# A change to a kernel

A Trainium2 kernel in raw Bass. Each change is traced through the code before it is run; then its result is given, and at the end why.

## The inputs

From the reference program:

~~~python
D_MODEL = 2048
BATCH = 1
SEQ = 256
DEPTH = 1
MEM_LEN = 256
CHUNK = 64
EPS = 1e-6
GLA_HEADS = 4
GLA_DK = D_MODEL // 16
GLA_DV = D_MODEL // 8
GLA_QK = GLA_HEADS * GLA_DK
GLA_V = GLA_HEADS * GLA_DV
GLA_RANK = 16
GLA_TAU = 16.0
GDN_HEADS = 8
GDN_DK = D_MODEL // 16
GDN_DV = D_MODEL // 16
GDN_QK = GDN_HEADS * GDN_DK
GDN_V = GDN_HEADS * GDN_DV
CONV_W = 4
XA_HEADS = 4
XA_DH = D_MODEL // 8
XA_W = XA_HEADS * XA_DH
N_BRANCH = 3
D_FF = ((8 * D_MODEL // 3 + 255) // 256) * 256
IN_SIZES = (GLA_QK, GLA_QK, GLA_V, GLA_RANK, GLA_V,
            2 * GDN_QK + GDN_V, GDN_HEADS, GDN_HEADS, GDN_V,
            XA_W, N_BRANCH * D_MODEL)
W_IN_COLS = sum(IN_SIZES)
kernel_name = "hybrid_gla_gdn_memxattn_macaron"
_drawn_inputs = setup_inputs
def setup_inputs(seed: int = 0) -> dict:
    key = jax.random.key(seed)
    ks = iter(list(jax.random.split(key, 40)))
    L = DEPTH
    def dense(shape, fan_in):
        return jax.random.normal(next(ks), shape, jnp.float32) * (fan_in ** -0.5)
    def gain(n):
        return 1.0 + 0.02 * jax.random.normal(next(ks), (L, n), jnp.float32)
    x = jax.random.normal(next(ks), (BATCH, SEQ, D_MODEL), jnp.float32)
    mem = jax.random.normal(next(ks), (BATCH, MEM_LEN, D_MODEL), jnp.float32)
    dt = jnp.exp(jax.random.uniform(next(ks), (L, GDN_HEADS), jnp.float32,
                                    jnp.log(1e-3), jnp.log(1e-1)))
    gdn_dt_bias = dt + jnp.log(-jnp.expm1(-dt))
    gdn_a_log = jnp.log(jax.random.uniform(next(ks), (L, GDN_HEADS), jnp.float32, 1.0, 16.0))
    return {
        "x": x,
        "mem": mem,
        "n_ffn1_pre": gain(D_MODEL),
        "w_ffn1_gu": dense((L, D_MODEL, 2 * D_FF), D_MODEL),
        "w_ffn1_down": dense((L, D_FF, D_MODEL), D_FF),
        "n_ffn1_post": gain(D_MODEL),
        "n_mix_pre": gain(D_MODEL),
        "w_in": dense((L, D_MODEL, W_IN_COLS), D_MODEL),
        "gla_w_lr2": dense((L, GLA_RANK, GLA_QK), GLA_RANK),
        "gla_b_lr": 0.1 * jax.random.normal(next(ks), (L, GLA_QK), jnp.float32),
        "gla_norm": gain(GLA_DV),
        "gdn_conv": dense((L, CONV_W, 2 * GDN_QK + GDN_V), CONV_W),
        "gdn_a_log": gdn_a_log,
        "gdn_dt_bias": gdn_dt_bias,
        "gdn_norm": gain(GDN_DV),
        "mem_norm": gain(D_MODEL),
        "w_mem_kv": dense((L, D_MODEL, 2 * XA_W), D_MODEL),
        "w_up_gla": dense((L, GLA_V, D_MODEL), GLA_V),
        "w_up_gdn": dense((L, GDN_V, D_MODEL), GDN_V),
        "w_up_xa": dense((L, XA_W, D_MODEL), XA_W),
        "w_out": dense((L, D_MODEL, D_MODEL), D_MODEL),
        "n_mix_post": gain(D_MODEL),
        "n_ffn2_pre": gain(D_MODEL),
        "w_ffn2_gu": dense((L, D_MODEL, 2 * D_FF), D_MODEL),
        "w_ffn2_down": dense((L, D_FF, D_MODEL), D_FF),
        "n_ffn2_post": gain(D_MODEL),
    }
def setup_inputs(seed=0):
    import zlib
    import numpy as np
    out = dict(_drawn_inputs(seed))
    spreads = {}
    factors = {'n_ffn1_pre': 2.868,
     'n_ffn1_post': 4.085,
     'gla_norm': 132.684,
     'gdn_norm': 132.445,
     'mem_norm': 29.717,
     'n_mix_post': 3.944,
     'n_ffn2_pre': 18.825,
     'n_ffn2_post': 93.76,
     'gla_b_lr': 2.807}
    for name, (base, spread) in spreads.items():
        noise = np.random.default_rng([zlib.crc32(name.encode()), seed]).standard_normal(out[name].shape)
        drawn = base * np.exp(spread * noise) if base else spread * noise
        out[name] = __import__('jax').numpy.asarray(drawn.astype(out[name].dtype))
    for name, factor in factors.items():
        out[name] = (out[name] * factor).astype(out[name].dtype)
    return out
~~~

## The kernel

This version passes the check below. Parts that the changes do not touch are left out, as marked.

~~~python
import math
import concourse.bass as bass
from concourse import mybir
from contextlib import ExitStack
D = 2048
SEQ = 256
P = 128
NT = SEQ // P
D_FF = ((8 * D // 3 + 255) // 256) * 256
CW = 512
UK = 2
RING = 4
RAW = 2 * RING
LOOK = RING
EPS = 1e-6
GLA_H, GLA_DK, GLA_DV = 4, D // 16, D // 8
# ... lines 17 to 19 left out
GLA_QK, GLA_V, RANK = GLA_H * GLA_DK, GLA_H * GLA_DV, 16
# ... lines 21 to 38 left out
KT_F = D_FF // P
KT_O = GLA_V // P
U_D, U_F, U_O = KT_D // UK, KT_F // UK, KT_O // UK
# ... lines 42 to 48 left out
UB, QB = {}, {}
# ... lines 50 to 66 left out
T_X, T_U, T_M3, T_H2 = 0, 4, 8, 9
R_X, R_MEM, R_D1, R_H1, R_OUT, R_H2, R_D2 = range(7)
LOADED = 48
NORMS = [(R_X, None), (R_MEM, None), (R_D1, None), (R_H1, None), (R_OUT, 0), (R_OUT, 1), (R_H2, None), (R_D2, 0), (R_D2, 1)]
# ... lines 71 to 77 stand in the diff
        "pe_once": ("small_done", "small_rows", "lrT_done", "gsum_done"),
        "dve_once": ("wsm_lo", "beta", "a_bias", "softplus_sum", "logdecay", "g_hi", "g_lo", "g_out", "g_rest", "neg_beta", "eye")}
ACT_GROUP = ("qexp_ready", "dec_ready", "xq_ready", "sq_ready", "sq_hi", "rn_log", "rn_ready", "xa_exp",
             "kb_ready", "probT_ready", "xa_hi", "gqk_ready", "lsl_ready", "bias_c", "gxe_ready", "wT_ready", "attx_ready",
             "state_ready", "gsq_ready", "osq_ready", "gln", "oln", "grn_ready", "orn_ready")
LOG_SCALE = -0.5 * math.log(GDN_D)
def hybrid_layer(nc, a, out, h_dram, mk_dram, mv_dram):
# ... lines 85 to 91 left out
    with ExitStack() as ctx:
        def sb(name, shape, dt=fp32):
            return ctx.enter_context(nc.sbuf_tensor(name, shape, dt))
        def overlay(*groups):
            made = {}
            most, size = 0, {fp32: 4, f32r: 4, mybir.dt.bfloat16: 2}
            for group in groups:
                total = 0
                with ExitStack() as c:
                    for name, shape, dt in group:
                        made[name] = c.enter_context(nc.sbuf_tensor(name, shape, dt))
                        n = size[dt]
                        for s in shape[1:]:
                            n *= s
                        total += -(-n // 32) * 32
                most = max(most, total)
            sb("held_" + groups[0][0][0], [P, most // 4])
            return made
        sems = {}
        def sem(name):
            if name not in sems:
                sems[name] = ctx.enter_context(nc.semaphore(name))
            return sems[name]
# ... lines 115 to 122 left out
        whi = sb("whi", [P, RING, UK, CW], f32r)
        ov = overlay([("raw", [P, RAW, UK, CW], fp32)], [("wlo", [P, RAW, UK, CW], f32r)])
        raw, wlo = ov["raw"], ov["wlo"]
        ov = overlay(
            [("act_hi", [P, KT_F, SEQ], f32r), ("act_lo", [P, KT_F, SEQ], f32r)],
            [("u_hi", [P, KT_D, SEQ], f32r), ("u_lo", [P, KT_D, SEQ], f32r),
             ("o_hi", [P, 3, KT_O, SEQ], f32r), ("o_lo", [P, 3, KT_O, SEQ], f32r),
             ("msum", [P, NT, CW], fp32), ("mtmp", [P, NT, CW], fp32)],
            [("below", [P, 2 * KT_D, SEQ], fp32), ("mkn", [P, NT, CW], fp32), ("mvn", [P, NT, CW], fp32),
             ("mkT", [P, 4, SEQ], fp32), ("wsm", [P, KT_D, 32], fp32), ("wsm2", [P, KT_D, 64], f32r),
             ("small_T", [64, SEQ], fp32)],
# ... lines 134 to 141 stand in the diff
        mkn, mvn, mkT, wsm, wsm2 = (ov[k] for k in ("mkn", "mvn", "mkT", "wsm", "wsm2"))
        wsmh, wsml = wsm2[:, :, 0:32], wsm2[:, :, 32:64]
        small_T, vec, convn, post_a = ov["small_T"], ov["vec"], ov["convn"], ov["post_a"]
        res_mix, post_mix = ov["res_mix"], ov["post_mix"]
        U4 = [P, 4, P]
        ov = overlay(
# ... lines 148 to 158 left out
            [("res_ffn2", [P, NT, D], fp32), ("post_ffn2", [P, D], fp32)])
        zbh, zbl, sqh, sql = (ov[k] for k in ("zbh", "zbl", "sqh", "sql"))
        x_hi, x_lo = ov["x_hi"], ov["x_lo"]
        m_turned, m_swapped = ov["m_turned"][:, :], ov["m_swapped"][:, :]
        block_res, block_post = (None, res_mix, ov["res_ffn2"]), (None, post_mix, ov["post_ffn2"])
        sq, decT, dec, zb, kbn, kend, qe = (ov[k] for k in ("sq", "decT", "dec", "zb", "kbn", "kend", "qe"))
        zg, gqk, cb, xqT, ge, gq = (ov[k] for k in ("zg", "gqk", "cb", "xqT", "ge", "gq"))
        att, rg, mkh, mvh = (ov[k] for k in ("att", "rg", "mkh", "mvh"))
        attx = cb[:, 0, :]
        pairs, att0, att1 = att[:, 0, :, :], att[:, 1, 0, :], att[:, 1, 1, :]
        own = xqT[:, 0, :].rearrange("p (t n) -> p t n", n=P)
        ov = overlay(
            [("nat", [P, NT, D], fp32), ("res", [P, 2, NT, CW], fp32)],
            [("pr", [P, 4, NT, CW], fp32), ("yr", [P, 10, SEQ], fp32)],
# ... lines 173 to 185 stand in the diff
            return v[:, 2 * SEVEN_AT[0]:2 * SEVEN_AT[0] + N7 * step, :].rearrange("p (s k) n -> p s k n", k=step)[:, :, 0:UK, :]
        def gate_t(t):
            return nat[:, t, 0:CW]
        def up_t(t):
            return nat[:, t, CW:2 * CW]
# ... lines 191 to 223 left out
        blk = sb("blk", [P, 6, P], mybir.dt.bfloat16)
# ... lines 225 to 240 left out
        rsw = sb("rsw", [P, 7, NT])
        rs = sb("rs", [P, 7, NT])
        bias_c = sb("bias_c", [P, 1])
        mx = sb("mx", [P, 4, NT])
# ... lines 245 to 252 stand in the diff
            return mix[:, b, :].rearrange("p (u n) -> p u n", n=P)
        def m2(b):
            return mix[:, b, :].rearrange("p (u n) -> p u n", n=SEQ)
        def units(w):
            return w.rearrange("(u k p) n -> u p k n", k=UK, p=P)
# ... lines 258 to 266 left out
        hi_ready, lo_ready, unit_used = sem("hi_ready"), sem("lo_ready"), sem("unit_used")
        raw_full = [sem(f"raw_full{s}") for s in range(RAW)]
        acc_out = [sem("acc_out0"), sem("acc_out1")]
# ... lines 270 to 272 left out
        def at(base, i, per, j):
            return base + i * per + j
        def per_chunk(f, i, per, j):
            return at((f * (N_GU - 1) - 1) * per, i, per, j)
        def sevens(f, i, s, per, j):
            return at((f * (N_GU - 1) - 1) * N7 * per, i, N7 * per, s * per + j)
# ... lines 279 to 285 left out
        def swap_act(n):
            nc.gpsimd.wait_ge(sem("act_turned"), n + 1)
            nc.gpsimd.wait_ge(sem("act_lo"), n + 1)
            swap_quarters(swapped, turned, sem("act_swapped"))
# ... lines 290 to 305 left out
        def _(sp):
            def load(n, j, pieces):
                s = j % RAW
                if not isinstance(n, int) or n >= RAW:
                    sp.wait_ge(unit_used, n - RAW + 1)
                col, left = 0, LOADED
                for src in pieces:
# ... lines 313 to 315 left out
                    sp.dma_start(raw[:, s, :, col:col + w], src).then_inc(raw_full[s], inc)
# ... lines 317 to 404 left out
        def _(pl):
# ... lines 406 to 452 left out
            def rsqrt(k, half=False, t=None):
# ... lines 454 to 457 left out
                pl.tensor_scalar(rsw[:, k, ts], ssum[:, k, ts], f / D, f * EPS, ALU.mult, ALU.add).then_inc(sem("norm_mean"), 1)
# ... lines 459 to 470 left out
            def fetch_block(b, post):
                pl.dma_start(block_post[b][:, :], post.broadcast_to([P, D])).then_inc(sem("post_in"), 16)
# ... lines 473 to 506 left out
            pl.dma_start(wsm[:, :, 0:RANK], w_all[:, :, IN_LR:IN_LR + RANK]).then_inc(sem("small_in"), 16)
            pl.dma_start(wsm[:, :, RANK:32], w_all[:, :, IN_B:IN_B + 2 * GDN_H]).then_inc(sem("small_in"), 16)
# ... lines 509 to 525 left out
            for g in range(NG):
# ... lines 527 to 542 left out
                pl.tensor_tensor(zg4, zg4, dnorm[:, :].unsqueeze(1).broadcast_to([P, 4, P]), ALU.mult).then_inc(sem("zg_ready"), 1)
# ... lines 544 to 559 left out
                for i in range(BLOCK - 1):
# ... lines 561 to 564 left out
                    pl.tensor_tensor(xcol[:, :, i + 1:], xcol[:, :, i + 1:], term[:, :, i + 1:], ALU.subtract).then_inc(sem("substituted"), 1)
# ... lines 566 to 583 left out
        def _(pe):
            def unit(n, j, hi, lo, k0, par, first, last, before):
                s, l = j % RING, j % RAW
                pe.wait_ge(lo_ready, n + 1)
# ... lines 588 to 602 left out
            def front(f, q):
                n0, tq = UB[f"gu{f + 1}"], (T_X, T_H2)[f]
                if f == 1:
                    pe.wait_ge(acc_out[0], q)
                for t in range(NT):
                    for j in range(SKEW):
                        if t == 0:
                            pe.wait_ge(lo_ready, n0 + j + 1)
# ... lines 611 to 623 left out
            def back(n0, j0, count, hi, lo, par, after=None):
                for t in range(NT):
                    for j in range(count - SKEW, count):
                        if t == 0:
                            pe.wait_ge(lo_ready, n0 + j + 1)
# ... lines 629 to 648 left out
            def gu(f, i, first):
# ... lines 650 to 661 left out
                for half in range(2):
                    chunk(at(base, i, 2 * U_D, half * U_D), half * U_D, U_D, x_hi, x_lo, half, q + i, between,
# ... lines 664 to 668 left out
            def quads(f, i):
                base, qa = UB[f"gu{f + 1}"], QB[f"gu{f + 1}"] // 2
                freed = {(0, 0): (sem("gate_row"), at(f * N_GU, i, 1, 0)), (0, 1): (acc_out[0], qa + i),
                         (1, 0): (sem("up_row"), at(f * N_GU, i, 1, 0)), (1, 1): (acc_out[1], qa + i)}
                def eight(q):
                    for c in range(2):
                        j = 2 * q + c
                        pe.wait_ge(lo_ready, at(base, i, 2 * U_D, j) + 1)
                        for t in range(NT):
                            if q == 0:
                                pe.wait_ge(*freed[c, t])
                            for k in range(UK):
                                rows, cols = UK * q + k, slice(t * P, (t + 1) * P)
                                ins = products(acc[:, c, t, :], (x_hi[:, rows, cols], x_lo[:, rows, cols]),
                                               (whi[:, j % RING, k, :], wlo[:, j % RAW, k, :]),
                                               q == 0 and k == 0, q == QUADS - 1 and k == UK - 1)
                            if q == QUADS - 1 and t == 0:
                                ins.then_inc(sem("row_done"), 1)
                        ins.then_inc(unit_used, 1)
                def seven(q, s):
# ... lines 689 to 695 stand in the diff
                        pe.wait_ge(sem("side_lo"), f + 1)
                        if f == 0:
                            pe.wait_ge(sem("vecT_ready"), 3)
                    pe.wait_ge(lo_ready, at(base, i, 2 * U_D, g) + 1)
                    products(mix[:, 0, :], x(0, TOP), w(g, 0), first, last)
                    products(acc[:, 0, 0, :], x(1, TOP), w(g, 1), False, False).then_inc(unit_used, 1)
                    pe.wait_ge(lo_ready, at(base, i, 2 * U_D, u) + 1)
                    products(mix[:, 3, :], extra(1), w(u, 0), first, last)
                    products(acc[:, 1, 0, :], extra(2), w(u, 1), False, False).then_inc(unit_used, 1)
                    pe.wait_ge(sem("sum_lo"), sevens(f, i, s, 1, 1))
                    products(mix[:, 1, :], x(0, BOTTOM), total(0), first, last)
                    products(mix[:, 2, :], extra(0), total(1), first, last)
                    products(acc[:, 0, 1, :], x(1, BOTTOM), total(2), False, False).then_inc(sem("sum_used"), 1)
                for q in range(QUADS):
                    if q in SEVEN_AT:
                        seven(q, SEVEN_AT.index(q))
# ... lines 712 to 786 left out
            def mixer_steps(slot, g):
# ... lines 788 to 791 left out
                need = lambda name, n=None: pe.wait_ge(*(in_group(name, g) if n is None else (sem(name), n)))
# ... lines 793 to 857 left out
                for i, l in enumerate(LEVELS):
                    if j == 6 + 2 * l:
                        need("xt_ready", g * 3 + i + 1)
                        need("lleft_ready", g * 3 + i + 1)
                        for h in range(2):
                            two = slice(2 * h, 2 * h + 2)
# ... lines 864 to 882 left out
                if j == 10:
                    need("gqk_ready")
                    nc.tensor.matmul(mix[:, 3, 0:SEQ], lr2g[:, :], lrT[:, :], start=True, stop=True).then_inc(sem("gla_lr"), 1)
# ... lines 886 to 991 left out
        def _(ac):
            act = nc.scalar.activation
            def split(n, per_i, j):
                i, n0, per = per_i
                if isinstance(n, int):
                    l, loads = (n + LOOK) % RAW, (n + LOOK) // RAW + 1
                else:
                    l, loads = (n0 + j + LOOK) % RAW, i * (per // RAW) + ((n0 + j + LOOK) // RAW + 1)
                ac.wait_ge(raw_full[l], loads * LOADED)
                ac.wait_ge(unit_used, n + 1)
                act(whi[:, l % RING], raw[:, l], ACT.Copy).then_inc(hi_ready, 1)
# ... lines 1003 to 1007 left out
            def squares(k, c, src):
                for t in range(NT):
# ... lines 1010 to 1012 left out
                    act(junk[:, :], src[:, t, :], ACT.Square, accum_out=ssp[:, k, t, c:c + 1]).then_inc(sem("squared"), 1)
            def square_rows(n, b, t):
# ... lines 1015 to 1020 left out
                act(junk[:, :], acc[:, 1, t, :], ACT.Square, accum_out=ssp[:, k, t, 3:4]).then_inc(sem("squared"), 1)
            def square_product(n, par, b, c):
                k = (None, R_OUT, R_D2)[b]
                ac.wait_ge(unit_used, n + 1)
                for t in range(NT):
# ... lines 1026 to 1028 left out
                    act(junk[:, :], acc[:, par, t, :], ACT.Square, accum_out=ssp[:, k, t, c:c + 1]).then_inc(sem("squared"), 1)
# ... lines 1030 to 1040 left out
            def upper(tq, dst, pair, gain=None, scale=1.0):
                v = mix[:, 2 * pair:2 * pair + 2, :].rearrange("p b (k s) -> p (b k) s", s=SEQ)
                ac.wait_ge(t_done, tq + 1)
                if gain is None:
                    act(dst, v, ACT.Copy, scale=scale).then_inc(t_hi, 2)
# ... lines 1046 to 1052 left out
            def upper_act(n, dst):
                ac.wait_ge(sem("act_swapped"), 256 * n + 256)
                act(blocks(dst), swapped.rearrange("p (q b l) -> p b q l", q=4, l=32), ACT.Copy).then_inc(sem("act_hi"), 1)
            def upper_turned(dst, src, gain, done):
                for k in range(4):
                    ins = act(by_token(dst)[:, k], by_block(src)[:, k], ACT.Copy, scale=vecT[:, gain + k:gain + k + 1])
                ins.then_inc(done, 1)
            def take_out(n, par, dst, k):
                ac.wait_ge(unit_used, n + 1)
                for t in range(NT):
                    ins = act(dst[:, t, :], acc[:, par, t, :], ACT.Copy, scale=rs[:, k, t:t + 1])
                ins.then_inc(acc_out[par], 1)
            def gu(f, i, first):
                n0, q = UB[f"gu{f + 1}"], QB[f"gu{f + 1}"] // 2
                def tasks(j):
# ... lines 1068 to 1072 left out
                    if first and f == 0 and j == U_D:
                        ac.wait_ge(sem("vecT_done"), 2)
                        act(vecT[:, KT_D:], mix[:, 3, KT_D:4 * KT_D + 4], ACT.Copy).then_inc(sem("vecT_ready"), 1)
                        act(convT[:, :, :, :].rearrange("p a b c -> p (a b c)"), mix[:, 3, P:P + TAPS * 24],
                            ACT.Copy).then_inc(sem("vecT_ready"), 1)
                        ac.wait_ge(sem("vecT_ready"), 3)
                    if j == U_D - 1:
                        ac.wait_ge(sem("norm_rs"), norm_at((R_X, R_H2)[f]))
                        ac.wait_ge(t_lo, half_tiles((T_X, T_H2)[f] + 4))
                        if f == 1:
                            ac.wait_ge(sem("h_stored"), 8 * 16)
                        ac.wait_ge(unit_used, at(n0, i, 2 * U_D, j) + 1)
# ... lines 1085 to 1095 stand in the diff
                def silu(t):
                    act(gate_t(t), gate_t(t), ACT.Silu, scale=rs[:, (R_X, R_H2)[f], t:t + 1]).then_inc(sem("gated"), 1)
                for j in range(2 * U_D):
                    s = SEVEN_AT.index((j + LOOK) // 2) if (j + LOOK) // 2 in SEVEN_AT else None
                    if s is not None and j % 2:
                        ac.wait_ge(sem("sums"), sevens(f, i, s, 4, 3))
                    split(at(n0, i, 2 * U_D, j), (i, n0, 2 * U_D), j)
                    if s is not None and j % 2:
                        ac.wait_ge(sem("sums"), sevens(f, i, s, 4, 4))
                        act(wsum_hi[:, :, :], wsum[:, :, :], ACT.Copy).then_inc(sem("sum_hi"), 1)
                    if j == UPPER_AT:
                        upper_act(f * N_GU - 1 + i, act_hi[:, ds(i * 4 - 4, 4), :])
                    if j == 2 * SEVEN_AT[-1]:
                        ac.wait_ge(unit_used, at(n0, i, 2 * U_D, j) + 1)
                        ac.wait_ge(sem("product"), at(f * N_GU, i, 1, 0))
                        act(gate_t(0), mix[:, 0, :], ACT.Copy).then_inc(sem("first_copied"), 1)
                    if j == 2 * U_D - 2:
                        ac.wait_ge(sem("gate_row"), at(f * N_GU, i, 1, 1))
                        silu(0)
                        ac.wait_ge(acc_out[0], at(q, i, 1, 1))
# ... lines 1116 to 1118 left out
            def down(f):
                n0, q = UB[f"down{f + 1}"], QB[f"down{f + 1}"] // 2
                def tasks(j):
# ... lines 1122 to 1127 left out
                    if f == 0 and j + 2 * U_F * i - MEM_TIME in MEM_AT:
                        c = MEM_AT.index(j + 2 * U_F * i - MEM_TIME)
                        ac.wait_ge(*rows_swapped(R_MEMORY + c))
                        upper_turned(x_hi[:, 4 * c:4 * c + 4, :], swapped, 2 * KT_D + 4 * c, sem("rows_hi"))
# ... lines 1132 to 1147 left out
            def memory():
                def tasks(j):
# ... lines 1150 to 1156 left out
                    if j == SPLIT_SMALL:
                        ac.wait_ge(sem("small_in"), 6 * 16)
                        act(wsmh, wsm[:, :, :], ACT.Copy).then_inc(once("wsm_hi")[0], 1)
# ... lines 1160 to 1174 left out
            def small_steps(j):
                if j == 0:
                    ac.wait_ge(*once("small_done"))
                    act(small_T[:, :], mix[0:64, 0, 0:SEQ], ACT.Copy).then_inc(once("small_T_ready")[0], 1)
                if j == 2:
# ... lines 1180 to 1185 left out
                    act(stw[:, 0], small[:, :, RANK:RANK + GDN_H], ACT.Tanh, scale=0.5).then_inc(once("tanh_b")[0], 1)
                if j == 3:
                    ac.wait_ge(*once("lrT_done"))
                    act(lrT[:, :], mix[0:RANK, 1, 0:SEQ], ACT.Copy).then_inc(once("lrT_ready")[0], 1)
# ... lines 1190 to 1199 left out
            def mixer_steps(slot, g):
# ... lines 1201 to 1203 left out
                need = lambda name, n=None: ac.wait_ge(*(in_group(name, g) if n is None else (sem(name), n)))
# ... lines 1205 to 1217 left out
                if j == 2:
# ... lines 1219 to 1222 left out
                    act(xqT[:, :, :], m2(3), ACT.Copy).then_inc(in_group("xq_ready")[0], 1)
                    need("conv_done", g * 3 + 1)
                    act(conv[:, 0:2, :], conv[:, 0:2, :], ACT.Silu).then_inc(sem("conv_silu"), 1)
                if j == 3:
# ... lines 1227 to 1233 left out
                    act(sqh[:, :, :], sq[:, :, :], ACT.Copy).then_inc(in_group("sq_hi")[0], 1)
# ... lines 1235 to 1247 left out
                if j == 6:
# ... lines 1249 to 1254 left out
                    act(probT[:, :, :], m2(3), ACT.Copy).then_inc(in_group("probT_ready")[0], 1)
                if j == 7:
                    need("xa_o")
                    act(o_hi[:, 2, ds(g * 2, 2), :], m2(3), ACT.Copy).then_inc(in_group("xa_hi")[0], 1)
                if j == 9:
                    need("gla_in")
                    act(gqk[:, 0, :], m2(3)[:, 0, :], ACT.Copy, scale=GLA_DK ** -0.5)
                    act(gqk[:, 1, :], m2(3)[:, 1, :], ACT.Copy).then_inc(in_group("gqk_ready")[0], 1)
# ... lines 1263 to 1269 left out
                for i, l in enumerate(LEVELS):
                    if j == 6 + 2 * l:
                        need("ux_done", g * 3 + i + 1)
                        act(tinv, m4(2)[:, 0:2, :], ACT.Copy).then_inc(sem("tinv_ready"), 1)
                for n in range(4):
                    if j == 11 + 2 * n:
                        lo = 1 if n == 0 else 0
                        need("gd_ready", g * 4 + n + 1)
                        act(ge[:, lo:2, :], ge[:, lo:2, :], ACT.Abs).then_inc(sem("gabs"), 1)
                        need("gabs", g * 4 + n + 1)
                        act(ge[:, lo:2, :], ge[:, lo:2, :], ACT.Exp, scale=-1.0 / GLA_TAU).then_inc(sem("gexp"), 1)
                if j == 19:
                    need("gla_s", g * 4 + 4)
                    act(bias_c[:, :], cb[:, 0, P - 1:P], ACT.Copy, scale=1.0 / GLA_TAU).then_inc(in_group("bias_c")[0], 1)
# ... lines 1284 to 1286 left out
                if j == 20:
                    need("gdn_uw")
                    act(wTn, m4(2)[:, 0:2, :], ACT.Copy).then_inc(in_group("wT_ready")[0], 1)
                if j == 21:
                    need("gla_x")
                    act(attx, mix[:, 3, 0:P], ACT.Copy).then_inc(in_group("attx_ready")[0], 1)
                    need("gdn_s")
                    act(state, m4(1)[:, 0:2, :], ACT.Copy).then_inc(in_group("state_ready")[0], 1)
# ... lines 1295 to 1387 left out
            act(vecT[:, 0:KT_D], mix[:, 3, 0:KT_D], ACT.Copy).then_inc(sem("vecT_ready"), 1)
            ac.wait_ge(sem("vecT_ready"), 1)
            for s in range(RING):
# ... lines 1391 to 1393 left out
                act(whi[:, s], raw[:, s], ACT.Copy).then_inc(hi_ready, 1)
# ... lines 1395 to 1417 left out
        def _(ve):
            tt, stt, ts = nc.vector.tensor_tensor, nc.vector.scalar_tensor_tensor, nc.vector.tensor_scalar
            def split(n, j):
                l = (n + LOOK) % RAW if isinstance(n, int) else (j + LOOK) % RAW
                ve.wait_ge(hi_ready, n + LOOK + 1)
                tt(wlo[:, l], raw[:, l], whi[:, l % RING].bitcast(fp32), ALU.subtract).then_inc(lo_ready, 1)
# ... lines 1424 to 1428 left out
            def lower(tq, dst, dst_hi, pair, gain=None, scale=None):
                v = mix[:, 2 * pair:2 * pair + 2, :].rearrange("p b (k s) -> p (b k) s", s=SEQ)
                hi = dst_hi.bitcast(fp32)
# ... lines 1432 to 1460 left out
            def norm_sum(k, t=None):
                ts = slice(0, NT) if t is None else slice(t, t + 1)
                ve.wait_ge(sem("squared"), 8 * k + 8 - (t == 0))
                nc.vector.tensor_reduce(ssum[:, k, ts], ssp[:, k, ts], AXX, ALU.add).then_inc(sem("norm_sum"), 1)
            def residual_rows(b, t, c):
# ... lines 1466 to 1470 left out
                ins = stt(nat[:, t, cs], nat[:, t, cs], rs[:, k, t:t + 1], block_res[b][:, t, cs], ALU.mult, ALU.add)
                ins.then_inc(sem("h_first" if t == 0 else "h_ready"), 1)
            def residual(b, k, c):
# ... lines 1474 to 1481 left out
                tt(nat[:, :, cs], nat[:, :, cs], res[:, c % 2], ALU.add).then_inc(sem("h_ready"), 1)
            def gu(f, i, first):
                n0, q = UB[f"gu{f + 1}"], QB[f"gu{f + 1}"] // 2
                k = (R_X, R_H2)[f]
                def tasks(j):
                    if first and j == 1:
                        first_lower(f, 2)
                    if first and j == 4:
                        first_lower(f, 3)
                    if first and j == 6:
# ... lines 1492 to 1503 stand in the diff
                        ve.wait_ge(acc_out[0], q + i + 1)
                        for t in range(NT):
                            stt(up_t(t), acc[:, 1, t, :], rs[:, k, t:t + 1], gate_t(t), ALU.mult,
                                ALU.mult).then_inc((sem("up_row"), acc_out[1])[t], 1)
                        ve.wait_ge(acc_out[1], q + i + 1)
                        nc.vector.engine_nop().then_inc(sem("product"), 1)
                slots(n0, i, 2 * U_D, tasks)
            def sides(f):
                xh, xl = seven_rows(x_hi).bitcast(fp32), seven_rows(x_lo).bitcast(fp32)
                a11, a12, a21, a22 = (a_sum[:, :, k, cols] for cols in (TOP, BOTTOM) for k in range(UK))
                step = lambda n: ve.wait_ge(sem("side"), 5 * f + n)
# ... lines 1515 to 1518 left out
                tt(a_sum, xh, xl, ALU.add).then_inc(sem("side"), 1)
                step(1)
                tt(side[:, :, 3, :], a21, a22, ALU.subtract).then_inc(sem("side"), 1)
                tt(side[:, :, 1, :], a21, a11, ALU.subtract).then_inc(sem("side"), 1)
                step(2)
                tt(side[:, :, 0, :], a11, side[:, :, 3, :], ALU.subtract).then_inc(sem("side"), 1)
                step(4)
                tt(side[:, :, 2, :], a12, side[:, :, 0, :], ALU.subtract).then_inc(sem("side"), 1)
            def quads(f, i):
                n0, q = UB[f"gu{f + 1}"], QB[f"gu{f + 1}"] // 2
                k = (R_X, R_H2)[f]
                def weight_sums(j, s):
                    g, u = (j + LOOK) % RAW, (j + LOOK + 1) % RAW
                    for l in (g, u):
                        loads = i * (2 * U_D // RAW) + ((n0 + j + LOOK) // RAW + 1)
                        ve.wait_ge(raw_full[l], loads * LOADED)
                    if s:
                        ve.wait_ge(sem("sum_used"), sevens(f, i, s, 1, 0))
                    tt(wsum[:, 0, :], raw[:, g, 0, :], raw[:, u, 0, :], ALU.add).then_inc(sem("sums"), 1)
                    ve.wait_ge(sem("sums"), sevens(f, i, s, 4, 1))
                    tt(wsum[:, 1, :], wsum[:, 0, :], raw[:, u, 1, :], ALU.add).then_inc(sem("sums"), 1)
                    tt(raw[:, u, 0, :], raw[:, u, 0, :], raw[:, u, 1, :], ALU.add).then_inc(sem("sums"), 1)
# ... lines 1541 to 1546 stand in the diff
                    if j == LOWER_AT:
                        rows = ds(i * 4 - 4, 4)
                        lower_act(f * N_GU - 1 + i, act_lo[:, rows, :], act_hi[:, rows, :])
                    if j == 2 * SEVEN_AT[-1] + 2:
                        ve.wait_ge(sem("sum_used"), sevens(f, i, N7 - 1, 1, 1))
                        ve.wait_ge(sem("first_copied"), per_chunk(f, i, 1, 1))
                        tt(up_t(0), mix[:, 2, :], gate_t(0), ALU.subtract).then_inc(sem("combined"), 1)
                        ve.wait_ge(sem("combined"), per_chunk(f, i, 4, 1))
                        tt(gate_t(1), mix[:, 3, :], up_t(0), ALU.add).then_inc(sem("combined"), 1)
                    if j == 2 * SEVEN_AT[-1] + 3:
                        tt(up_t(0), mix[:, 1, :], up_t(0), ALU.add).then_inc(sem("combined"), 1)
                        ve.wait_ge(sem("combined"), per_chunk(f, i, 4, 2))
                        tt(up_t(1), mix[:, 1, :], gate_t(1), ALU.add).then_inc(sem("combined"), 1)
                    if j == 2 * U_D - 2:
# ... lines 1561 to 1579 stand in the diff
                ve.wait_ge(sem("gated"), per_chunk(f, i, 2, 2))
                ve.wait_ge(acc_out[1], at(q, i, 1, 1))
                for t in range(NT):
                    ins = stt(up_t(t), up_t(t), rs[:, k, t:t + 1], gate_t(t), ALU.mult, ALU.mult)
# ... lines 1584 to 1595 left out
            def turn(f, n, ready):
# ... lines 1597 to 1599 left out
                for t in range(NT):
                    ins = nc.vector.transpose(turned.rearrange("p (j k t l) -> p t k j l", j=4, t=NT, l=32)[:, t],
                                              nat[:, t, CW:2 * CW].rearrange("p (k j l) -> p k j l", j=4, l=32))
                ins.then_inc(sem("act_turned"), 1)
            def lower_act(n, dst, hi):
                ve.wait_ge(sem("act_hi"), n + 1)
                v = lambda t: t.rearrange("p k (t q l) -> p (k t) q l", t=NT, l=32)
                tt(v(dst), swapped.rearrange("p (q b l) -> p b q l", q=4, l=32), v(hi).bitcast(fp32),
                   ALU.subtract).then_inc(sem("act_lo"), 1)
# ... lines 1609 to 1634 left out
            def down(f):
                n0, q = UB[f"down{f + 1}"], QB[f"down{f + 1}"] // 2
                def tasks(j):
# ... lines 1638 to 1643 left out
                    if f == 0 and j + 2 * U_F * i in MEM_AT:
                        c = MEM_AT.index(j + 2 * U_F * i)
                        ve.wait_ge(sem(f"res_in{c % 2}"), 16 * (c // 2 + 1))
                        turn_rows(turned, res[:, c % 2], sem("rows_turned"))
                    if f == 0 and j + 2 * U_F * i - MEM_TIME in MEM_AT:
# ... lines 1649 to 1651 left out
                        lower_turned(x_lo[:, rows, :], x_hi[:, rows, :], swapped, 2 * KT_D + 4 * c, sem("rows_lo"))
# ... lines 1653 to 1658 left out
            def memory():
                def tasks(j):
# ... lines 1661 to 1678 left out
                    if j == SPLIT_SMALL:
                        ve.wait_ge(*once("wsm_hi"))
                        tt(fold[:, :], ident[0:64, 0:32], ident[0:64, 32:64], ALU.add)
                        tt(wsml, wsm[:, :, :], wsmh.bitcast(fp32), ALU.subtract).then_inc(once("wsm_lo")[0], 1)
                slots(UB["mem"], 0, 4 * U_D, tasks)
            def small_steps(j):
                if j == 2:
                    ve.wait_ge(*once("tanh_b"))
                    ts(st[:, 2], stw[:, 0], 0.5, 0.5, ALU.mult, ALU.add).then_inc(once("beta")[0], 1)
                    tt(stw[:, 1], small[:, :, RANK + GDN_H:32], dtb[:, :].unsqueeze(1).broadcast_to([P, NT, GDN_H]),
                       ALU.add).then_inc(once("a_bias")[0], 1)
                if j == 4:
                    ve.wait_ge(*once("softplus"))
                    stt(stw[:, 2], stw[:, 1], 0.0, stw[:, 2], ALU.max, ALU.add).then_inc(once("softplus_sum")[0], 1)
# ... lines 1693 to 1699 left out
                    tt(st[:, 6], st[:, 0], ghr[:, :, :].bitcast(fp32), ALU.subtract).then_inc(once("g_lo")[0], 1)
                    ve.wait_ge(*once("g_lo"))
                if j == 8:
# ... lines 1703 to 1706 left out
                    tt(stw[:, 0], mix[:, 2, 16:32].rearrange("p (t h) -> p t h", t=NT), st[:, 1], ALU.subtract).then_inc(once("g_rest")[0], 1)
# ... lines 1708 to 1710 left out
                    nc.vector.tensor_reduce(eye[:, :], ident.rearrange("p (o c) -> p c o", c=BLOCK), AXX, ALU.add).then_inc(once("eye")[0], 1)
                    ve.wait_ge(*once("eye"))
            def mixer_steps(slot, g):
# ... lines 1714 to 1716 left out
                need = lambda name, n=None: ve.wait_ge(*(in_group(name, g) if n is None else (sem(name), n)))
# ... lines 1718 to 1745 left out
                if j == SPLIT_SUMS:
                    need("sq_hi")
                    tt(sql[:, :, :], sq[:, :, :], sqh[:, :, :].bitcast(fp32), ALU.subtract).then_inc(sem("sq_split"), 1)
# ... lines 1749 to 1791 left out
                for i, l in enumerate(LEVELS):
# ... lines 1793 to 1796 left out
                    if j == 7 + 2 * l:
                        need("xz_done", g * 3 + i + 1)
                        upper = halves(xinv, l, 1)
                        tt(upper, upper, m4(1)[:, 0:2, :].rearrange("p h (t b m) -> p (h t) b m", t=NT, m=1 << l),
                           ALU.subtract).then_inc(sem("x_ready"), 1)
                        if i < 2:
                            left(i + 1)
                if j == 8:
                    need("xa_hi")
                    tt(o_lo[:, 2, ds(g * 2, 2), :], m2(3), o_hi[:, 2, ds(g * 2, 2), :].bitcast(fp32), ALU.subtract).then_inc(sem("xa_lo"), 1)
                if j == 10:
                    need("lsl", g * 2 + 1)
                    ts(lsn, mix[:, 3, 0:SEQ], blr[:, 0:1], 0.0, ALU.add, ALU.min).then_inc(sem("lsn_ready"), 1)
# ... lines 1810 to 1817 left out
                for n in range(4):
# ... lines 1819 to 1826 left out
                    if j == 13 + 2 * n:
# ... lines 1828 to 1832 left out
                        if n == 3:
                            need("att_ready", g * 4 + 4)
                            tt(pairs[:, 0, :], pairs[:, 0, :], pairs[:, 1, :], ALU.add).then_inc(sem("pairs_ready"), 1)
# ... lines 1836 to 1856 left out
                if j == 20:
# ... lines 1858 to 1862 left out
                    tt(att[:, 1], att[:, 1], own, ALU.add).then_inc(sem("att_sum"), 1)
# ... lines 1864 to 1873 left out
                if j == 23:
                    need("gsq_ready")
                    nc.vector.tensor_reduce(gss[:, :], gq[:, :, :], AXX, ALU.add).then_inc(sem("gss_ready"), 1)
                    need("osq_ready")
                    nc.vector.tensor_reduce(oss[:, :], osq[:, :, :], AXX, ALU.add).then_inc(sem("oss_ready"), 1)
# ... lines 1879 to 1932 left out
            def up(p):
                def tasks(j):
                    if j % U_O == U_O - 1:
# ... lines 1936 to 1939 left out
                        if br == 0:
                            if n:
                                ve.wait_ge(sem("rows_turned"), R_MIXED + n)
                            stt(msum[:, :, :], gates[:, k], 1.0, acc[:, k % 2], ALU.add, ALU.mult).then_inc(acc_out[k % 2], 1)
                        else:
                            stt(mtmp[:, :, :], gates[:, k], 1.0, acc[:, k % 2], ALU.add, ALU.mult).then_inc(acc_out[k % 2], 1)
                            ve.wait_ge(acc_out[k % 2], QB[f"up{p}"] // 2 + k // 2 + 1)
                            ve.wait_ge(acc_out[(k - 1) % 2], QB[f"up{p}"] // 2 + (k - 1) // 2 + 1)
                            tt(msum[:, :, :], msum[:, :, :], mtmp[:, :, :], ALU.add).then_inc(sem("m_ready"), 1)
# ... lines 1949 to 2035 left out
~~~

## The check

Each version is built for the chip and then run in the instruction-level simulator with its race detector on. The run must end, and the outputs must be finite and agree with the reference within bounds. A version can fail by a data race, a semaphore race, a deadlock, NaN or inf, wrong values, a read of memory that it has not written, or a refusal by the build. The simulator fills memory that was never written with NaN and refuses most reads of bytes that still belong to an earlier tile. The race detector takes semaphore waits and drains, with what follows from them, as order. Queue order serves between TensorE's matmuls and transposes, except in the row-tile case below; on another engine it does not order a compute instruction's write after an earlier compute instruction's read, whatever the distance. It also counts as data races, when nothing orders them, two engines on one PSUM bank and 32-partition quadrant, reads included; two matmuls from different row tiles of one tiling mode into one bank and quadrant; and two Pool instructions in which different Q7 cores both read or both write the same 16 partitions, the cores being counted from each operand's start partition. A wait on an engine's compute instruction covers its earlier compute instructions. Most reads of SBUF or PSUM bytes last written under another tensor's name are refused, padding included.

## Change 1, to the kernel above

~~~diff
--- before.py
+++ after.py
@@ -71,7 +71,7 @@
 SKEW = RING
 QUADS = U_D
 TURN_AT, UPPER_AT, LOWER_AT = 2, 11, 12
-SEVEN_AT = (2, 5)
+SEVEN_AT = (2, 4, 6)
 N7 = len(SEVEN_AT)
 SPLIT_SMALL = 20
 ONCE = {"act_once": ("wsm_hi", "small_T_ready", "small_out", "tanh_b", "lrT_ready", "softplus", "exp_g", "exp_rest"),
@@ -134,8 +134,8 @@
             [("below_post", [P, 80, SEQ], fp32), ("post_a", [P, 2, CW], fp32)],
             [("res_mix", [P, NT, D], fp32), ("post_mix", [P, D], fp32)],
             [("vec", [4 * KT_D + 4, P], fp32), ("convn", [TAPS * 24, P], fp32)],
-            [("below_sh", [P, KT_F - 4, SEQ], fp32), ("side_hi", [P, N7, 3, P], f32r), ("below_pad", [P, 1, SEQ], fp32),
-             ("below_sl", [P, KT_F - 4, SEQ], fp32), ("side_lo", [P, N7, 3, P], f32r)])
+            [("below_sh", [P, KT_F - 4, SEQ], fp32), ("side_hi", [P, 8, P], f32r),
+             ("below_sl", [P, KT_F - 4, SEQ], fp32), ("side_lo", [P, 8, P], f32r)])
         side_hi, side_lo = ov["side_hi"], ov["side_lo"]
         act_hi, act_lo, u_hi, u_lo = ov["act_hi"], ov["act_lo"], ov["u_hi"], ov["u_lo"]
         o_hi, o_lo, msum, mtmp = ov["o_hi"], ov["o_lo"], ov["msum"], ov["mtmp"]
@@ -173,13 +173,13 @@
             [("gates", [P, 6, NT, CW], fp32)],
             [("below_wsum", [P, NT, D], fp32), ("wsum", [P, 3, CW], fp32), ("wsum_hi", [P, 3, CW], f32r)],
             [("below_norms", [P, 26, SEQ], fp32), ("gnorm", [P, GLA_DV], fp32), ("dnorm", [P, GDN_D], fp32)],
+            [("below_side", [P, NT, D], fp32), ("below_side2", [P, 3, CW], fp32), ("side", [P, N7, 4, P], fp32)],
             [("below_wsl", [P, NT, D], fp32), ("wsum_lo", [P, 3, CW], f32r)])
         nat, res, pr, yr, gates = (ov[k] for k in ("nat", "res", "pr", "yr", "gates"))
         wsum, wsum_hi, wsum_lo = ov["wsum"], ov["wsum_hi"], ov["wsum_lo"]
-        gnorm, dnorm = ov["gnorm"], ov["dnorm"]
+        gnorm, dnorm, side = ov["gnorm"], ov["dnorm"], ov["side"]
         turned, swapped = nat[:, 0, D // 2:D], nat[:, 1, D // 2:D]
-        a_sum = turned.rearrange("p (s k n) -> p s k n", s=N7, k=UK)
-        side = swapped.rearrange("p (s m n) -> p s m n", s=N7, n=P)
+        a_sum = wsum[:, :, :].rearrange("p s (k n) -> p s k n", k=UK)
         TOP, BOTTOM = slice(0, P), slice(P, 2 * P)
         def seven_rows(v):
             step = 2 * (SEVEN_AT[1] - SEVEN_AT[0])
@@ -245,8 +245,18 @@
         oss = sb("oss", [P, 4])
         gss = sb("gss", [P, NT])
         lr2g = sb("lr2g", [RANK, P])
-        ov = overlay([("junk", [P, CW], mybir.dt.bfloat16)], [("lrT", [RANK, SEQ], fp32)])
+        ov = overlay([("junk", [P, CW], mybir.dt.bfloat16)], [("lrT", [RANK, SEQ], fp32)],
+                     [("last_side_hi", [P, P], f32r), ("last_side_lo", [P, P], f32r)])
         junk, lrT = ov["junk"], ov["lrT"]
+        last_side = ov["last_side_hi"], ov["last_side_lo"]
+        def side_tile(s, m):
+            n = 3 * s + m
+            return (side_hi[:, n, :], side_lo[:, n, :]) if n < 8 else (last_side[0][:, :], last_side[1][:, :])
+        def side_parts():
+            two = lambda v: v[:, 0:6, :].rearrange("p (s m) n -> p s m n", m=3)
+            return ((two(side_hi), two(side_lo), side[:, 0:2, 0:3, :]),
+                    (side_hi[:, 6:8, :], side_lo[:, 6:8, :], side[:, 2, 0:2, :]),
+                    (last_side[0][:, :], last_side[1][:, :], side[:, 2, 2, :]))
         acc = ctx.enter_context(nc.psum_tensor("acc", [P, 2, NT, CW], fp32))
         mix = ctx.enter_context(nc.psum_tensor("mix", [P, 4, CW], fp32))
         def m4(b):
@@ -689,7 +699,7 @@
                     g, u = 2 * q, 2 * q + 1
                     first, last = s == 0, s == N7 - 1
                     x = lambda k, cols: (x_hi[:, UK * q + k, cols], x_lo[:, UK * q + k, cols])
-                    extra = lambda m: (side_hi[:, s, m, :], side_lo[:, s, m, :])
+                    extra = lambda m: side_tile(s, m)
                     w = lambda j, k: (whi[:, j % RING, k, :], wlo[:, j % RAW, k, :])
                     total = lambda m: (wsum_hi[:, m, :], wsum_lo[:, m, :])
                     if first:
@@ -1085,11 +1095,13 @@
                         for t in range(NT):
                             act(gate_t(t), acc[:, 0, t, :], ACT.Silu,
                                 scale=rs[:, (R_X, R_H2)[f], t:t + 1]).then_inc((sem("gate_row"), acc_out[0])[t], 1)
-                    if j == 13:
+                    if j == 14:
                         ac.wait_ge(unit_used, at(n0, i, 2 * U_D, j) + 1)
                         ac.wait_ge(sem("side"), 5 * f + 5)
                         act(seven_rows(x_hi)[:, :, 0, BOTTOM], side[:, :, 3, :], ACT.Copy)
-                        act(side_hi[:, :, :, :], side[:, :, 0:3, :], ACT.Copy).then_inc(sem("side_hi"), 1)
+                        for hi, lo, v in side_parts():
+                            ins = act(hi, v, ACT.Copy)
+                        ins.then_inc(sem("side_hi"), 1)
                 slots(n0, i, 2 * U_D, tasks)
             def quads(f, i):
                 n0, q = UB[f"gu{f + 1}"], QB[f"gu{f + 1}"] // 2
@@ -1492,12 +1504,13 @@
                         norm_sum(k)
                     if j == 11:
                         sides(f)
-                    if j == 14:
+                    if j == 15:
                         ve.wait_ge(sem("side_hi"), f + 1)
                         tt(seven_rows(x_lo)[:, :, 0, BOTTOM], side[:, :, 3, :],
                            seven_rows(x_hi)[:, :, 0, BOTTOM].bitcast(fp32), ALU.subtract)
-                        tt(side_lo[:, :, :, :], side[:, :, 0:3, :], side_hi[:, :, :, :].bitcast(fp32),
-                           ALU.subtract).then_inc(sem("side_lo"), 1)
+                        for hi, lo, v in side_parts():
+                            ins = tt(lo, v, hi.bitcast(fp32), ALU.subtract)
+                        ins.then_inc(sem("side_lo"), 1)
                     if j == 2 * U_D - 1:
                         ve.wait_ge(sem("norm_rs"), norm_at(k))
                         ve.wait_ge(unit_used, at(n0, i, 2 * U_D, j) + 1)
@@ -1541,6 +1554,11 @@
                     ve.wait_ge(sem("sums"), sevens(f, i, s, 4, 2))
                     tt(wsum[:, 2, :], wsum[:, 1, :], raw[:, g, 1, :], ALU.add).then_inc(sem("sums"), 1)
                     ve.wait_ge(sem("sums"), sevens(f, i, s, 4, 4))
+                def split_pair(n, j):
+                    g = (j + LOOK) % RAW - 1
+                    ve.wait_ge(hi_ready, n + LOOK + 1)
+                    tt(wlo[:, g:g + 2], raw[:, g:g + 2], whi[:, g % RING:g % RING + 2].bitcast(fp32),
+                       ALU.subtract).then_inc(lo_ready, 2)
                 def tasks(j):
                     if j == TURN_AT:
                         turn(f, f * N_GU - 1 + i, at(f * N_GU, i, 1, 0))
@@ -1561,19 +1579,24 @@
                         ve.wait_ge(sem("row_done"), per_chunk(f, i, 2, 1))
                         tt(gate_t(0), acc[:, 0, 0, :], gate_t(0), ALU.add).then_inc(sem("gate_row"), 1)
                         ve.wait_ge(unit_used, at(n0, i, 2 * U_D, j) + 1)
+                        ve.wait_ge(sem("combined"), per_chunk(f, i, 4, 2))
                         tt(gate_t(1), acc[:, 0, 1, :], gate_t(1), ALU.subtract).then_inc(acc_out[0], 1)
                     if j == 2 * U_D - 1:
                         ve.wait_ge(sem("row_done"), per_chunk(f, i, 2, 2))
-                        ve.wait_ge(sem("combined"), per_chunk(f, i, 4, 4))
+                        ve.wait_ge(sem("combined"), per_chunk(f, i, 4, 3))
                         tt(up_t(0), acc[:, 1, 0, :], up_t(0), ALU.add).then_inc(sem("up_row"), 1)
                         ve.wait_ge(unit_used, at(n0, i, 2 * U_D, j) + 1)
+                        ve.wait_ge(sem("combined"), per_chunk(f, i, 4, 4))
                         tt(up_t(1), acc[:, 1, 1, :], up_t(1), ALU.add).then_inc(acc_out[1], 1)
                 for j in range(2 * U_D):
                     tasks(j)
                     s = SEVEN_AT.index((j + LOOK) // 2) if (j + LOOK) // 2 in SEVEN_AT else None
                     if s is not None and j % 2 == 0:
                         weight_sums(j, s)
-                    split(at(n0, i, 2 * U_D, j), j)
+                    if s is not None:
+                        split(at(n0, i, 2 * U_D, j), j)
+                    elif j % 2:
+                        split_pair(at(n0, i, 2 * U_D, j), j)
                     if s is not None and j % 2:
                         ve.wait_ge(sem("sum_hi"), sevens(f, i, s, 1, 1))
                         tt(wsum_lo[:, :, :], wsum[:, :, :], wsum_hi[:, :, :].bitcast(fp32), ALU.subtract).then_inc(sem("sum_lo"), 1)
~~~

### Trace

1. The hunks in order.
 - `SEVEN_AT` goes from (2, 5) to (2, 4, 6), so `N7` is 3.
 - `side_hi`/`side_lo` become [P, 8, P] and the pad goes.
 - `side` moves to the third part of the `nat` overlay, and `a_sum` becomes a view of `wsum`.
 - `last_side_hi`/`last_side_lo` join the `junk` overlay. `side_tile` and `side_parts` are new.
 - `seven` takes its extra operand from `side_tile`.
 - The ACT side split goes from j 13 to 14 in three pieces, and the DVE one from 14 to 15.
 - `split_pair` is new: one subtraction for two slots, `lo_ready` +2.
 - Waits on `combined` at (4,2), (4,3) and (4,4) enter the tail of DVE `quads`. The loop uses `split_pair` on odd j outside the sevens.

2. Indices. With 16 row tiles and U_D = 8, `step` is 2*(4-2) = 4, so `seven_rows` covers rows 4 to 16 in three groups and keeps rows 4,5, 8,9 and 12,13. `seven` uses `UK * q + k` at q = 2, 4, 6: the same rows. `side_tile`: s=0 gives 0..2, s=1 gives 3..5, s=2 gives 6, 7 and then the last pair. `side_parts` fills 0..5, 6..7 and the last pair in that order. These agree.

3. Space. KT_F is 44. `below_sh` 40 rows + `side_hi` 8*128 = 4 rows gives 44, so `side_lo` starts at row 84 and ends at 88, the size of `act_hi` + `act_lo`. `side` is 3*4*128 = 1536 words, after 4096 + 1536, ending at 7168 as `wsum_hi` does. `last_side` is 512 + 512 bytes against 1024 for `junk`. No overlay grows.

4. Does `a_sum` in `wsum` or `side` over `wsum_hi` collide with the first sums of chunk 1? The last DVE read of `a_sum` carries the fifth `side` increment; ACT waits `5 * f + 5` and raises `side_hi`, on which DVE waits at j = 15, before `weight_sums` writes `wsum`. ACT writes `wsum_hi` only after `sums` from that later DVE work, which covers the `side_lo` reads of `side`. Closed. What else may hold these bytes before slot 11 of the first chunk stands in left-out lines.

5. Is the x row overwritten too early? Row 12 is read by the up half at unit 8 + 6 = 14. ACT waits `unit_used` for unit 14, then writes `seven_rows(x_hi)[:, :, 0, BOTTOM]`; DVE follows through `side_hi`. Units 0 to 14 are done by then. Closed.

6. Does `junk` destroy `last_side`? Squares for the norm of this block precede ACT's `norm_rs` wait at j = 7. The printed body of ACT `quads` has no Square, and `square_product` waits on a unit of a later product. Closed on the printed lines.

7. `split_pair` slots: j=3 gives g = 7-1 = 6, ring 2:4; j=7 gives 3-1 = 2; j=11 gives 6; j=13 gives 1-1 = 0, ring 0:2; j=15 gives 2. The wait `n + LOOK + 1` with the odd n covers both units. Can the delay block PE? Unit 14 gets its low part at slot 11, and slots 12 to 15 wait on units up to 15, whose low part also came at 11. No cycle.

8. Sums: at s=1, j=4 of chunk 1, DVE waits `sum_used` >= -3+3+1 = 1, given by the seven on units 4 and 5, whose low parts and `sum_lo` came at slots 0 and 1. At s=2, j=8, it waits for 2, from units 8 and 9. For s=0 of the next chunk the `sum_used` wait in the tail (3 at chunk 1) covers the `wsum` bytes. Closed.

9. The tail, with `SEVEN_AT[-1]` = 6: `2 * SEVEN_AT[-1] + 2` is 14 and `+ 3` is 15; before they were 12 and 13. `2 * U_D - 2` is 14 and `2 * U_D - 1` is 15. The blocks now share slots. DVE order in chunk 1 (combined base 0):
 - j=14: `up_t(0)` = mix 2 - `gate_t(0)`, combined 1; wait 1; `gate_t(1)` = mix 3 + `up_t(0)`, combined 2.
 - j=14, second block: `gate_t(0)` gets acc[0,0], `gate_row`; wait unit 14; wait combined 2; `tt(gate_t(1), acc[:, 0, 1, :], gate_t(1), ALU.subtract).then_inc(acc_out[0], 1)`.
 - j=15: `up_t(0)` += mix 1, combined 3; wait combined 2; `tt(up_t(1), mix[:, 1, :], gate_t(1), ALU.add)`, combined 4.

10. Which `gate_t(1)` should the last line read? Formerly it ran at slot 13, ahead of the slot-14 subtraction, and took mix 3 + `up_t(0)`. Now the subtraction stands before it, so it reads bytes meant to be consumed already. Is there a wait between? Its only preceding wait is combined 2, which is raised before the subtraction; nothing on DVE waits for `acc_out[0]` there, and slot 14 has no split in between. On the same engine this read after a write is unordered: the Trainium skill's Vector engine page states that its pipeline drain does not make a same-engine read after a write safe without a semaphore.

11. ACT enters as well. At j=14 it runs `silu(0)`, then `ac.wait_ge(acc_out[0], at(q, i, 1, 1))`, the value that the moved subtraction raises. The lines that follow are left out, but DVE later waits for two `gated` increments per chunk, and `silu(t)` writes `gate_t(t)` in place. A `silu(1)` there would overwrite `gate_t(1)` while DVE's slot-15 read is ordered after nothing of it. The new waits (4,3) and (4,4) guard `up_t(0)` and `up_t(1)` only.

12. Even if order happened to hold, `up_t(1)` would be mix 1 plus the finished gate row or its SiLU, hence wrong values. The new wait at (4,2) protects the subtraction's input but not the later reader of the overwritten bytes; a wait at 4 there could not be met, since 4 comes from slot 15 on the same queue.

13. Ranking: the unordered accesses to `gate_t(1)` occur in the first `quads` chunk on every schedule, and the race detector meets them during the run; wrong outputs would appear only at the end. The forecast is a data race, with wrong values beneath it.

Verdict before the run: it fails with a data race (chance of passing: 4 in 100).

### Result

The version failed with a data race.

~~~text
RaceCondition: Single-core race (core 0)
READ(nat) without proper synchronization with prior op WRITE(nat) which is DVE instruction #89, but this READ is only synchronized with DVE instructions through #87.
Prior Instruction I-13492 : DVE TensorTensor wait:S[combined]>=R[DVE_tmp_13489] out=[dt.float32@nat_set+2048:[[4096, 128], [1, 512]]] in=[dt.float32@acc_set+512:[[2048, 128], [1, 512]], dt.float32@nat_set+2048:[[4096, 128], [1, 512]]] op=AluOpType.subtract  update:S[acc_out0]++1
Current Instruction I-13495 : DVE TensorTensor wait:S[combined]>=R[DVE_tmp_13489] out=[dt.float32@nat_set+2560:[[4096, 128], [1, 512]]] in=[dt.float32@mix_set+512:[[2048, 128], [1, 512]], dt.float32@nat_set+2048:[[4096, 128], [1, 512]]] op=AluOpType.add  update:S[combined]++1
~~~

## Trying a fix

Step 10 found this: I-13492 (#89) is the slot-14 subtraction into `gate_t(1)`, I-13495 the slot-15 sum into `up_t(1)`, ordered only through #87. The repair runs both slot-15 sums in slot 14, and the subtraction waits for the fourth `combined`.

~~~diff
--- before.py
+++ after.py
@@ -1572,7 +1572,6 @@
                         ve.wait_ge(sem("combined"), per_chunk(f, i, 4, 1))
                         tt(gate_t(1), mix[:, 3, :], up_t(0), ALU.add).then_inc(sem("combined"), 1)
-                    if j == 2 * SEVEN_AT[-1] + 3:
+                        ve.wait_ge(sem("combined"), per_chunk(f, i, 4, 2))
                         tt(up_t(0), mix[:, 1, :], up_t(0), ALU.add).then_inc(sem("combined"), 1)
-                        ve.wait_ge(sem("combined"), per_chunk(f, i, 4, 2))
                         tt(up_t(1), mix[:, 1, :], gate_t(1), ALU.add).then_inc(sem("combined"), 1)
                     if j == 2 * U_D - 2:
@@ -1580,5 +1579,5 @@
                         tt(gate_t(0), acc[:, 0, 0, :], gate_t(0), ALU.add).then_inc(sem("gate_row"), 1)
                         ve.wait_ge(unit_used, at(n0, i, 2 * U_D, j) + 1)
-                        ve.wait_ge(sem("combined"), per_chunk(f, i, 4, 2))
+                        ve.wait_ge(sem("combined"), per_chunk(f, i, 4, 4))
                         tt(gate_t(1), acc[:, 0, 1, :], gate_t(1), ALU.subtract).then_inc(acc_out[0], 1)
                     if j == 2 * U_D - 1:
~~~

All four `combined` increments now precede the subtraction on DVE, so its wait for 4 can be met, and `up_t(1)` reads the unfinished `gate_t(1)`. The wait for 2, placed first, also orders the rewrite of `up_t(0)` after its last read. ACT's wait on `acc_out[0]` then covers that reader. Counts per chunk stay 4. The remaining risk is a later fault of the moved overlays in the second feed-forward block, whose neighbours are partly left out. Chance of passing: 82 in 100.

The patched version passed the check.

The run confirms that the reordered tail ends without a race and with values in bounds; the patched version was not run on a chip. It cures the fault: the sum reads `gate_t(1)` before the subtraction rewrites it. It gives up having those two sums behind the gate rows' work on DVE, so the `gate_row` add now queues after them. No run tested the two hunks apart. The slot-15 waits on `combined` stay, already met.

## Why change 1 failed

The deciding rule is the check's: DVE queue order alone, with no wait or drain, does not order two DVE compute instructions that conflict on the same bytes, and a count raised before a write says nothing of that write. In the original kernel the add stood at slot 13, ahead of the subtraction, so this pair could not arise.

A chip is harmed too. In program order the add takes the already subtracted row. The Vector page calls drain no safeguard for such a read, but says that one intervening DVE op removed the measured staleness, and the `up_t(0)` add intervenes; hence the wrong value, not staleness, is the harm to expect (not run).

The trace in hindsight. One phrase is false: step 11 speaks of "the moved subtraction", but the subtraction stays at slot 14, and it is the add that moved, from 13 to 15. Steps 9 and 10 decided it and hold. Step 12's wrong values follow from the code but were not reached by a run; the repaired order removes them. Step 11's `silu(1)` rests on left-out ACT lines, and the message does not name it. Steps 4 and 6 rest partly on left-out lines; step 6's closing of `junk` stays unproved by this failure, though the patched version keeps that overlay and passed the simulator.

To carry over. When a constant moves a block to a later slot, list every in-place write that was behind its reads and now comes ahead of them. A wait on a count raised before that write neither orders nor corrects the read.
